# A change to a kernel

A Trainium2 kernel in Tile. Each change is traced through the code before it is run; then its result is given, and at the end why.

## The inputs

From the reference program:

~~~python
D_MODEL = 2048
BATCH = 1
SEQ = 512
DEPTH = 1
D_MIX = D_MODEL
NSA_WIDTH = D_MIX // 2
NSA_HEAD_DIM = 64
NSA_HEADS = NSA_WIDTH // NSA_HEAD_DIM
NSA_KV_HEADS = 4
NSA_GROUP = NSA_HEADS // NSA_KV_HEADS
NSA_KV_WIDTH = NSA_KV_HEADS * NSA_HEAD_DIM
CMP_BLOCK = 32
CMP_STRIDE = 16
CMP_HIDDEN = 4 * NSA_HEAD_DIM
SEL_BLOCK = 64
SEL_TOP = 8
SEL_BONUS = 1.0e4
WINDOW = 512
Q_BLOCK = 128
HGRN_WIDTH = D_MIX - NSA_WIDTH
HGRN_HEAD_DIM = 128
HGRN_HEADS = HGRN_WIDTH // HGRN_HEAD_DIM
HGRN_CHUNK = 64
EPS = 1e-6
NEG_INF = -1e30
IN_SPLITS = [NSA_WIDTH] + [NSA_KV_WIDTH] * 6 + [3 * NSA_HEADS, NSA_WIDTH] + [HGRN_WIDTH] * 4
D_IN = sum(IN_SPLITS)
kernel_name = "hymba_nsa_hgrn2_layer"
_drawn_inputs = setup_inputs
def setup_inputs(seed: int = 0) -> dict:
    key = jax.random.key(seed)
    ks = jax.random.split(key, 16)
    nrm = lambda k, shape, s: jax.random.normal(k, shape, dtype=jnp.float32) * s
    gain = lambda k, shape: 1.0 + nrm(k, shape, 0.02)
    return {
        "x": nrm(ks[0], (BATCH, SEQ, D_MODEL), 1.0),
        "norm_in": gain(ks[1], (DEPTH, D_MODEL)),
        "w_in": nrm(ks[2], (DEPTH, D_MODEL, D_IN), D_MODEL ** -0.5),
        "cmp_pe_k": nrm(ks[3], (DEPTH, CMP_BLOCK, NSA_HEAD_DIM), 0.1),
        "cmp_w1_k": nrm(ks[4], (DEPTH, CMP_BLOCK * NSA_HEAD_DIM, CMP_HIDDEN), (CMP_BLOCK * NSA_HEAD_DIM) ** -0.5),
        "cmp_w2_k": nrm(ks[5], (DEPTH, CMP_HIDDEN, NSA_HEAD_DIM), CMP_HIDDEN ** -0.5),
        "cmp_pe_v": nrm(ks[6], (DEPTH, CMP_BLOCK, NSA_HEAD_DIM), 0.1),
        "cmp_w1_v": nrm(ks[7], (DEPTH, CMP_BLOCK * NSA_HEAD_DIM, CMP_HIDDEN), (CMP_BLOCK * NSA_HEAD_DIM) ** -0.5),
        "cmp_w2_v": nrm(ks[8], (DEPTH, CMP_HIDDEN, NSA_HEAD_DIM), CMP_HIDDEN ** -0.5),
        "lower_bounds": nrm(ks[9], (DEPTH + 1, HGRN_WIDTH), 0.1),
        "nsa_out_norm": gain(ks[10], (DEPTH, NSA_WIDTH)),
        "hgrn_out_norm": gain(ks[11], (DEPTH, HGRN_WIDTH)),
        "w_out": nrm(ks[12], (DEPTH, D_MIX, D_MODEL), D_MIX ** -0.5),
        "final_norm": gain(ks[13], (D_MODEL,)),
    }
def setup_inputs(seed=0):
    import zlib
    import numpy as np
    out = dict(_drawn_inputs(seed))
    spreads = {}
    factors = {'norm_in': 2.769,
     'cmp_pe_k': 8.0,
     'nsa_out_norm': 32.608,
     'hgrn_out_norm': 31.459,
     'final_norm': 7.692,
     'cmp_pe_v': 4.57}
    for name, (base, spread) in spreads.items():
        noise = np.random.default_rng([zlib.crc32(name.encode()), seed]).standard_normal(out[name].shape)
        drawn = base * np.exp(spread * noise) if base else spread * noise
        out[name] = __import__('jax').numpy.asarray(drawn.astype(out[name].dtype))
    for name, factor in factors.items():
        out[name] = (out[name] * factor).astype(out[name].dtype)
    return out
~~~

## The kernel

This version passes the check below.

~~~python
from contextlib import ExitStack
import numpy as np
import concourse.bass as bass
import concourse.tile as tile
from concourse import mybir
from concourse._compat import with_exitstack
from concourse.masks import make_identity
FP32 = mybir.dt.float32
F32R = mybir.dt.float32r
I32 = mybir.dt.int32
AF = mybir.ActivationFunctionType
ALU = mybir.AluOpType
AX = mybir.AxisListType
P = 128
S = 512
D = 2048
NT = S // P
NK = D // P
HEADS = 16
GROUPS = 4
DH = 64
HH = 8
EPS = 1e-6
BIG = 1e30
WCOLS = 1024
WBUF = 10
NSLAB = 38
PJ = 4
AHEAD = 2
FILL = (62, 62.5, 62, 41)
KWB = 4
EVA = "AD"
C_Q, C_KC, C_VC, C_KS, C_VS, C_KW, C_VW, C_GT, C_ZA = 0, 1024, 1280, 1536, 1792, 2048, 2304, 2560, 2608
C_QH, C_FH, C_IH, C_ZH = 3632, 4656, 5680, 6704
@with_exitstack
def hymba_layer(ctx: ExitStack, tc: tile.TileContext, x, norm_in, w_in, pe_k, w1_k, w2_k,
                pe_v, w1_v, w2_v, lower_bounds, nsa_norm, hgrn_norm, w_out, final_norm, out):
    nc = tc.nc
    x2 = x.rearrange("b t d -> (b t) d")
    out2 = out.rearrange("b t d -> (b t) d")
    w_in2 = w_in.rearrange("l d c -> (l d) c")
    w_out2 = w_out.rearrange("l d c -> (l d) c")
    const = ctx.enter_context(tc.tile_pool(name="const", bufs=1))
    big = ctx.enter_context(tc.tile_pool(name="big", bufs=1))
    slab = ctx.enter_context(tc.tile_pool(name="slab", bufs=NSLAB))
    small = ctx.enter_context(tc.tile_pool(name="small", bufs=2))
    psum = ctx.enter_context(tc.tile_pool(name="psum", bufs=1, space=bass.MemoryType.PSUM))
    cnt = [0, 0]
    def nm(s):
        cnt[0] += 1
        return f"{s}_{cnt[0]}"
    def sl(dt=FP32):
        return slab.tile([P, 512], dt, name=nm("s"), tag="s")
    def b8(tag, dt=FP32):
        return big.tile([P, 2048], dt, name=nm(tag), tag=tag, bufs=1)
    def b4(tag, bufs, dt=FP32):
        return big.tile([P, WCOLS], dt, name=nm(tag), tag=tag, bufs=bufs)
    def pj():
        return psum.tile([P, 512], FP32, name=nm("pj"), tag="pj", bufs=PJ)
    def ps_lp():
        return psum.tile([P, 512], FP32, name=nm("lp"), tag="lp", bufs=2)
    def ps_tp():
        return psum.tile([P, 512], FP32, name=nm("tp"), tag="tp", bufs=1)
    def ps_ot():
        return psum.tile([P, 512], FP32, name=nm("ot"), tag="ot", bufs=1)
    def sm(n, tag, dt=FP32, bufs=2):
        return small.tile([P, n], dt, name=nm(tag), tag=tag, bufs=bufs)
    def run(*gens):
        st = [[g, t, 0.0] for g, t in gens]
        while st:
            e = min(st, key=lambda e: e[2] / e[1])
            try:
                c = next(e[0])
                e[2] = max([o[2] / o[1] for o in st if o is not e]) * e[1] + 1e-6 if c is None else e[2] + c
            except StopIteration:
                st.remove(e)
    def chain(*gens):
        for g in gens:
            yield from g
    def upto(gen, cost):
        while cost > 0:
            c = next(gen, None)
            if c is None:
                return
            cost -= c
            yield c
    ident = const.tile([P, P], FP32, name="ident")
    make_identity(nc, ident)
    def rsqrt(ss, n, inv, tag, bufs=2):
        a = sm(n, tag + "a", bufs=bufs)
        nc.vector.tensor_scalar(a, ss, inv, EPS, ALU.mult, ALU.add)
        yi = sm(n, tag + "i", I32, bufs=bufs)
        nc.vector.tensor_scalar(yi, a.bitcast(I32), 1, None, ALU.logical_shift_right)
        nc.vector.tensor_scalar(yi, yi, -1, 0x5F3759DF, ALU.mult, ALU.add)
        y = yi.bitcast(FP32)
        t = sm(n, tag + "t", bufs=bufs)
        for _ in range(3):
            nc.vector.tensor_tensor(t, y, y, ALU.mult)
            nc.vector.tensor_tensor(t, t, a, ALU.mult)
            nc.vector.tensor_scalar(t, t, -0.5, 1.5, ALU.mult, ALU.add)
            nc.vector.tensor_tensor(y, y, t, ALU.mult)
        return y
    warm = const.tile([1, 1], FP32, name="warm")
    nc.vector.memset(warm, 0.0)
    nc.scalar.activation(warm, warm, AF.Exp)
    rows_g = const.tile([16, P], FP32, name="rows_g")
    nc.sync.dma_start(out=rows_g, in_=norm_in.rearrange("l (k d) -> (l k) d", d=P))
    def load_raw(src, k0, kt, c0, c, eng=None):
        raw = b4("w", WBUF)[:, 0:kt * c].rearrange("p (k c) -> p k c", k=kt)
        (eng or nc.sync).dma_start(out=raw, in_=src[k0 * P:(k0 + kt) * P, c0:c0 + c].rearrange("(k p) c -> p k c", p=P))
        return raw
    FIRST = ((0, 2), (2, 2), (4, 4), (8, 4), (12, 4))
    xt, first_w = [], []
    for k0, kt in FIRST:
        cs = slice(k0 * P, (k0 + kt) * P)
        first_w.append(load_raw(w_in2, k0, kt, C_KC, 256))
        if kt == 2:
            w = b4("w", WBUF).rearrange("p (t c) -> p t c", t=NT)
            nc.sync.dma_start(out=w, in_=x2[:, cs].rearrange("(t p) c -> p t c", p=P))
            xt.append([w[:, t, :] for t in range(NT)])
        else:
            xt.append([sl() for _ in range(NT)])
            for t in range(NT):
                nc.sync.dma_start(out=xt[-1][t], in_=x2[t * P:(t + 1) * P, cs])
    rows = const.tile([64, P], FP32, name="rows")
    for r0, src in ((0, lower_bounds.rearrange("l (h d) -> (l h) d", d=P)),
                    (16, pe_k.rearrange("l (u i) d -> (l u) (i d)", i=2)),
                    (32, pe_v.rearrange("l (u i) d -> (l u) (i d)", i=2)),
                    (48, nsa_norm.rearrange("l (h d) -> (l h) d", d=P)),
                    (56, hgrn_norm.rearrange("l (h d) -> (l h) d", d=P))):
        nc.sync.dma_start(out=rows[r0:r0 + src.shape[0], :], in_=src)
    colp = ps_tp()
    nc.tensor.transpose(colp[:, 0:16], rows_g, ident[0:16, 0:16])
    col = const.tile([P, 80], FP32, name="col")
    nc.vector.tensor_copy(col[:, 0:16], colp[:, 0:16])
    hT = [[], []]
    for q in range(4):
        for part, tag in enumerate(("hh", "hl")):
            v = b8(f"{tag}{q}", F32R).rearrange("p (k t) -> p k t", k=4)
            hT[part] += [v[:, k, :] for k in range(4)]
    def split(src_ps, g, hi, lo):
        nc.scalar.mul(hi, src_ps, g)
        nc.vector.scalar_tensor_tensor(lo, src_ps, g, hi.bitcast(FP32), ALU.mult, ALU.subtract)
    def x_turn(c):
        k0, kt = FIRST[c]
        for k in range(kt):
            kk = k0 + k
            tps = (ps_lp, ps_tp, pj, ps_lp, ps_ot, pj)[kk % 6]()
            for t in range(NT):
                nc.tensor.transpose(tps[:, t * P:(t + 1) * P], xt[c][t][:, k * P:(k + 1) * P], ident)
            split(tps, col[:, kk:kk + 1], hT[0][kk], hT[1][kk])
    ss_in = const.tile([P, NT, 5], FP32, name="ss_in")
    def x_squares(c):
        n = FIRST[c][1] * P
        for t in range(NT):
            junk = sl()
            nc.scalar.activation(junk[:, 0:n], xt[c][t], AF.Square, accum_out=ss_in[:, t, c:c + 1])
    rs = const.tile([P, 2, NT], FP32, name="rs")
    rs_bc = const.tile([P, 512], FP32, name="rs_bc")
    def x_norm():
        ss = sm(NT, "ss")
        nc.vector.tensor_reduce(ss, ss_in, AX.X, ALU.add)
        nc.vector.tensor_copy(rs[:, 0, :], rsqrt(ss, NT, 1.0 / D, "rx"))
        nc.vector.tensor_scalar(rs[:, 1, :], rs[:, 0, :], 0.5, None, ALU.mult)
        bp = ps_tp()
        for t in range(NT):
            nc.tensor.transpose(bp[:, t * P:(t + 1) * P], rs[:, 0, t:t + 1].broadcast_to([P, P]), ident)
        nc.scalar.copy(rs_bc, bp)
    lbt = const.tile([P, 4, 8], FP32, name="lbt")
    lbB, lbA = lbt[:, 1], lbt[:, 3]
    def consts():
        colp = ps_tp()
        nc.tensor.transpose(colp[:, 0:64], rows, ident[0:64, 0:64])
        nc.vector.tensor_copy(col[:, 16:80], colp[:, 0:64])
        l0, l1 = col[:, 16:24], col[:, 24:32]
        mx = lbt[:, 0]
        nc.vector.tensor_tensor(mx, l0, l1, ALU.max)
        nc.vector.tensor_tensor(lbt[:, 1], l0, mx, ALU.subtract)
        nc.vector.tensor_tensor(lbt[:, 2], l1, mx, ALU.subtract)
        nc.scalar.activation(lbt[:, 1:3], lbt[:, 1:3], AF.Exp)
        nc.vector.tensor_tensor(lbt[:, 2], lbt[:, 2], lbt[:, 1], ALU.add)
        nc.vector.reciprocal(lbt[:, 2], lbt[:, 2])
        nc.vector.tensor_tensor(lbt[:, 0], lbt[:, 1], lbt[:, 2], ALU.mult)
        nc.vector.tensor_scalar(lbB, lbt[:, 0], -0.5, 0.5, ALU.mult, ALU.add)
        nc.vector.tensor_scalar(lbA, lbt[:, 0], 0.5, 0.5, ALU.mult, ALU.add)
    dist = const.tile([P, 512], FP32, name="dist")
    nc.gpsimd.iota(dist, pattern=[[-1, 512]], base=384, channel_multiplier=1,
                   allow_small_or_imprecise_dtypes=True)
    mbias = const.tile([P, 512], FP32, name="mbias")
    nc.gpsimd.memset(mbias, 0.0)
    nc.gpsimd.affine_select(out=mbias, in_=mbias, pattern=[[-1, 512]], compare_op=ALU.is_ge,
                            fill=BIG, base=384, channel_multiplier=1)
    distc = const.tile([P, NT, 32], FP32, name="distc")
    nc.gpsimd.iota(distc, pattern=[[P, NT], [-16, 32]], base=-31, channel_multiplier=1,
                   allow_small_or_imprecise_dtypes=True)
    maskc = const.tile([P, NT, 32], FP32, name="maskc")
    nc.gpsimd.memset(maskc, 0.0)
    nc.gpsimd.affine_select(out=maskc, in_=maskc, pattern=[[P, NT], [-16, 32]], compare_op=ALU.is_ge,
                            fill=BIG, base=-31, channel_multiplier=1)
    keepc = const.tile([P, NT, 32], FP32, name="keepc")
    nc.gpsimd.memset(keepc, 1.0)
    nc.gpsimd.affine_select(out=keepc, in_=keepc, pattern=[[P, NT], [-16, 32]], compare_op=ALU.is_ge,
                            fill=0.0, base=-31, channel_multiplier=1)
    hmf = [sl(), sl()]
    hmask = const.tile([P, 8, 128], I32, name="hmask")
    for m in hmf:
        nc.gpsimd.memset(m, 1.0)
    def window(v, h, step, lo, width):
        nc.gpsimd.affine_select(out=v, in_=v, pattern=[[0, 2], [-step, P // step], [0, h]], compare_op=ALU.is_ge,
                                fill=0.0, base=-lo, channel_multiplier=1)
        nc.gpsimd.affine_select(out=v, in_=v, pattern=[[0, 2], [step, P // step], [0, h]], compare_op=ALU.is_ge,
                                fill=0.0, base=lo + width - 1, channel_multiplier=-1)
    for mi, (h, step, lo, width) in enumerate([(1, 2, 0, 1), (2, 4, 0, 2), (4, 8, 2, 2), (4, 8, 0, 2),
                                               (8, 16, 0, 8), (16, 32, 8, 8), (16, 32, 0, 8)]):
        v = hmf[mi // 4][:, (mi % 4) * P:(mi % 4 + 1) * P]
        window(v.rearrange("p (j b h) -> p j b h", j=2, h=h), h, step, lo, width)
    for i in range(2):
        nc.gpsimd.tensor_copy(hmask[:, 4 * i:4 * i + 4, :].rearrange("p a b -> p (a b)"), hmf[i])
    def load_w(src, k0, kt, c0, c, wt=None, raw=None):
        if raw is None:
            raw = load_raw(src, k0, kt, c0, c)
        if wt is None:
            wt = (b4("w", WBUF, F32R), b4("w", WBUF, F32R))
        hi, lo = [w[:, 0:kt * c].rearrange("p (k c) -> p k c", k=kt) for w in wt]
        nc.scalar.copy(hi, raw)
        nc.vector.tensor_tensor(lo, raw, hi.bitcast(FP32), ALU.subtract)
        return hi, lo
    def first_proj(acc):
        acc += [pj(), pj()]
        nf = len(FIRST)
        def prepare(c):
            w = load_w(w_in2, FIRST[c][0], FIRST[c][1], C_KC, 256, raw=first_w[c])
            x_turn(c)
            return w
        w = prepare(0)
        for c, (k0, kt) in enumerate(FIRST):
            hi, lo = w
            for j in range(2):
                js = slice(j * P, (j + 1) * P)
                for k in range(kt):
                    kk = k0 + k
                    hh, hl = hT[0][kk], hT[1][kk]
                    nc.tensor.matmul(acc[j], hi[:, k, js], hh, start=kk == 0, stop=False)
                    nc.tensor.matmul(acc[j], hi[:, k, js], hl, start=False, stop=False)
                    nc.tensor.matmul(acc[j], lo[:, k, js], hh, start=False, stop=kk == NK - 1)
                if j == 0:
                    if c + 1 < nf:
                        w = prepare(c + 1)
                    x_squares(c)
    def proj_fm(acc, c0, c):
        n = c // P
        kt = min(8, WCOLS // c)
        acc += [pj() for _ in range(n)]
        mm = 0.215 * 3
        for k0 in range(0, NK, kt):
            hi, lo = load_w(w_in2, k0, kt, c0, c)
            for j in range(n):
                for k in range(kt):
                    kk = k0 + k
                    hh, hl = hT[0][kk], hT[1][kk]
                    wh, wl = hi[:, k, j * P:(j + 1) * P], lo[:, k, j * P:(j + 1) * P]
                    nc.tensor.matmul(acc[j], wh, hh, start=kk == 0, stop=False)
                    nc.tensor.matmul(acc[j], wh, hl, start=False, stop=False)
                    nc.tensor.matmul(acc[j], wl, hh, start=False, stop=kk == NK - 1)
                    if k % 4 == 3 or k == kt - 1:
                        yield mm * (k % 4 + 1)
    def proj_tm(acc, src, aT, c0, c, done=None):
        kt = WCOLS // c
        acc += [pj() for _ in range(NT)]
        mm = 0.215 * 3 * c / 512
        groups = [[(k0, min(kt, NK - k0))] for k0 in range(0, NK, kt)]
        if len(groups) > 2:
            groups[-2:] = [groups[-2] + groups[-1]]
        for gr in groups:
            end = sum(gr[-1])
            while end > len(aT[0]):
                yield None
            ws = [load_w(src, k0, n, c0, c) for k0, n in gr]
            for t in range(NT):
                o = acc[t][:, 0:c]
                for (k0, n), (hi, lo) in zip(gr, ws):
                    for k in range(n):
                        kk = k0 + k
                        ah, al = aT[0][kk][:, t * P:(t + 1) * P], aT[1][kk][:, t * P:(t + 1) * P]
                        nc.tensor.matmul(o, ah, hi[:, k, :], start=kk == 0, stop=False)
                        nc.tensor.matmul(o, al, hi[:, k, :], start=False, stop=False)
                        nc.tensor.matmul(o, ah, lo[:, k, :], start=False, stop=kk == NK - 1)
                if done is not None and end == NK:
                    done(t, acc[t])
                yield mm * (end - gr[0][0])
    kc_hi = const.tile([P, P], F32R, name="kc_hi")
    kc_lo = const.tile([P, P], F32R, name="kc_lo")
    vc_bd = [sl() for _ in range(2)]
    for v in vc_bd:
        nc.gpsimd.memset(v, 0.0)
    def blocks(acc, pcol):
        kv = []
        for j in range(2):
            f = sl()
            nc.vector.tensor_tensor(f, acc[j], rs_bc, ALU.mult)
            e, o = sl(), sl()
            nc.sync.dma_start(out=e[0:64, :], in_=f[0:64, :])
            nc.sync.dma_start(out=e[64:128, 0:511], in_=f[0:64, 1:512])
            nc.sync.dma_start(out=o[0:64, :], in_=f[64:128, :])
            nc.sync.dma_start(out=o[64:128, 0:511], in_=f[64:128, 1:512])
            kv += [e, o]
        blk = [sl() for _ in range(4)]
        for uq in range(4):
            b4_ = blk[uq].rearrange("p (u g n) -> p u g n", u=4, g=4)
            nc.gpsimd.memset(b4_[:, :, :, 31:32], 0.0)
            pe = col[:, pcol + uq * 4:pcol + uq * 4 + 4].unsqueeze(2).broadcast_to([P, 4, 31])
            for g in range(4):
                src = kv[g].rearrange("p (n u two) -> p u n two", u=8, two=2)
                n0 = uq // 2
                sv = src[:, (uq % 2) * 4:(uq % 2) * 4 + 4, n0:n0 + 31, 0]
                nc.vector.tensor_tensor(b4_[:, :, g, 0:31], sv, pe, ALU.add)
        return blk
    def compress(blk, w1, w2, is_k):
        w1h = []
        for u0 in range(0, 16, 4):
            w = b4("w", WBUF).rearrange("p (u c) -> p u c", u=4)
            nc.sync.dma_start(out=w, in_=w1[0, u0 * P:(u0 + 4) * P, :].rearrange("(u p) c -> p u c", p=P))
            w1h.append(w)
            if u0 == 0:
                w2t = sl()[:, 0:256].rearrange("p (f a d) -> p f a d", f=2, a=2)
                for a in range(2 if is_k else 1):
                    nc.sync.dma_start(out=w2t[:, :, a, :], in_=w2[0].rearrange("(f p) d -> p f d", p=P))
                h1p = [ps_lp(), ps_lp()]
            for u in range(u0, u0 + 4):
                for hf in range(2):
                    nc.tensor.matmul(h1p[hf][:, 0:P], w[:, u % 4, hf * P:(hf + 1) * P],
                                     blk[u // 4][:, (u % 4) * P:(u % 4 + 1) * P], start=u == 0, stop=u == 15)
            yield 1.7
        h1 = sl()
        a, b = h1[:, 0:256], h1[:, 256:512]
        for hf in range(2):
            nc.scalar.copy(a[:, hf * P:(hf + 1) * P], h1p[hf][:, 0:P])
        nc.vector.tensor_tensor(b, a, a, ALU.mult)
        nc.vector.tensor_scalar(b, b, 0.044715, 1.0, ALU.mult, ALU.add)
        nc.vector.tensor_tensor(b, b, a, ALU.mult)
        nc.scalar.activation(b, b, AF.Tanh, scale=float(np.sqrt(2.0 / np.pi)))
        nc.vector.scalar_tensor_tensor(b, b, 1.0, a, ALU.add, ALU.mult)
        yield 1.0
        cp = ps_tp()
        if is_k:
            for hf in range(2):
                nc.tensor.matmul(cp[:, 0:P], w2t[:, hf].rearrange("p a d -> p (a d)"), b[:, hf * P:(hf + 1) * P],
                                 start=hf == 0, stop=hf == 1)
            nc.scalar.mul(kc_hi, cp[:, 0:P], 0.5)
            nc.vector.scalar_tensor_tensor(kc_lo, cp[:, 0:P], 0.5, kc_hi.bitcast(FP32), ALU.mult, ALU.subtract)
        else:
            br = [sl(), sl()]
            for hf in range(2):
                nc.scalar.copy(br[hf].rearrange("p (g r n) -> p g r n", g=4, r=4),
                               b[:, hf * P:(hf + 1) * P].rearrange("p (g n) -> p g n", g=4).unsqueeze(2)
                               .broadcast_to([P, 4, 4, 32]))
            yield 0.5
            for g in range(4):
                for hf in range(2):
                    nc.tensor.matmul(cp[:, g * DH:(g + 1) * DH], br[hf][:, g * P:(g + 1) * P], w2t[:, hf, 0, :],
                                     start=hf == 0, stop=hf == 1)
            for r in range(4):
                pr = slice(r * 32, (r + 1) * 32)
                for i in range(2):
                    dst = vc_bd[i].rearrange("p (g c) -> p g c", g=2)[pr, :, r * DH:(r + 1) * DH]
                    src = cp[pr, i * P:(i + 1) * P].rearrange("p (g d) -> p g d", g=2)
                    if i:
                        nc.vector.tensor_scalar(dst, src, 0.5, None, ALU.mult)
                    else:
                        nc.scalar.mul(dst, src, 0.5)
        yield 0.5
    def split_dma(acc_ps, scale, dsts):
        f, hi, lo = sl(), sl(F32R), sl(F32R)
        nc.vector.scalar_tensor_tensor(f, acc_ps, scale, rs_bc, ALU.mult, ALU.mult)
        nc.scalar.copy(hi, f)
        nc.vector.tensor_tensor(lo, f, hi.bitcast(FP32), ALU.subtract)
        for dst, half_, part, half in dsts:
            src = (hi, lo)[part]
            nc.sync.dma_start(out=dst[half_ * 64:half_ * 64 + 64, :].bitcast(FP32),
                              in_=src[half * 64:half * 64 + 64, :].bitcast(FP32))
    kd = [[None, None] for _ in range(GROUPS)]
    q2 = [None] * HEADS
    def make_kd(g2, b):
        acc = []
        yield from proj_fm(acc, (C_KS, C_KW)[b] + g2 * P, P)
        if b == 0:
            t = [sl(F32R) for _ in range(4)]
            v = t
        else:
            t = [small.tile([P, 544], F32R, name=nm("kw"), tag="kw", bufs=KWB) for _ in range(4)]
            v = [a[:, 32:544] for a in t]
            for i in range(4):
                g = 2 * g2 + i // 2
                src = (kc_hi, kc_lo)[i % 2]
                nc.gpsimd.tensor_copy(t[i][:, 0:32], src[:, g * 32:(g + 1) * 32].bitcast(FP32))
        split_dma(acc[0], 1.0, [(v[0], 0, 0, 0), (v[0], 1, 0, 0), (v[1], 0, 1, 0), (v[1], 1, 1, 0),
                                (v[2], 0, 0, 1), (v[2], 1, 0, 1), (v[3], 0, 1, 1), (v[3], 1, 1, 1)])
        kd[2 * g2][b], kd[2 * g2 + 1][b] = t[0:2], t[2:4]
    def make_q(p):
        acc = []
        yield from proj_fm(acc, C_Q + p * P, P)
        qe, qo = sl(F32R), sl(F32R)
        split_dma(acc[0], -DH ** -0.5, [(qe, 0, 0, 0), (qe, 1, 1, 0), (qo, 0, 0, 1), (qo, 1, 1, 1)])
        q2[2 * p], q2[2 * p + 1] = qe, qo
    v_tok = [sl() for _ in range(NT)]
    gates = const.tile([P, NT, 48], FP32, name="gates")
    def vs_done(t, acc):
        nc.scalar.mul(v_tok[t][:, 0:256], acc[:, 0:256], rs[:, 0, t:t + 1])
    def vw_done(t, acc):
        nc.scalar.mul(v_tok[t][:, 256:512], acc[:, 0:256], rs[:, 0, t:t + 1])
        nc.scalar.activation(gates[:, t, :], acc[:, 256:304], AF.Tanh, scale=rs[:, 1, t:t + 1])
        nc.vector.tensor_scalar(gates[:, t, :], gates[:, t, :], 0.5, 0.5, ALU.mult, ALU.add)
    o_nsa = [None] * 8
    ycs = {}
    def slope(h):
        return float(np.float32(2.0 ** (-8.0 * (h + 1) / 16)))
    def head_setup(h):
        g, r = h // 4, h % 4
        if h % 2 == 0:
            o_nsa[h // 2] = sl()
        if r == 0:
            ycs[g] = sl()
        yv = ycs[g].rearrange("p (i r n) -> p i r n", i=4, r=4)[:, :, r, :]
        nc.gpsimd.tensor_scalar(yv, distc, slope(h), None, ALU.mult)
        nc.gpsimd.tensor_tensor(yv, yv, maskc, ALU.add)
        bias = sl()
        nc.vector.scalar_tensor_tensor(bias, dist, slope(h), mbias, ALU.mult, ALU.add)
        return {"h": h, "yv": yv, "bias": bias, "ls": sm(8, "ls", bufs=3), "pt": [[None] * 3 for _ in range(2)]}
    def scores(e, i, b):
        h, yv = e["h"], e["yv"]
        n = (i + 1) * P
        qs = q2[h][:, i * P:(i + 1) * P]
        kh, kl = kd[h // 4][b]
        lp = ps_lp()
        w = 32 if b == 1 and i < 3 else 0
        f = 0 if b == 0 or i < 3 else 32
        nc.tensor.matmul(lp[:, 0:n + w], qs, kh[:, f:f + n + w], start=True, stop=False)
        nc.tensor.matmul(lp[:, 0:n + w], qs, kl[:, f:f + n + w], start=False, stop=True)
        if b == 1 and i == 0:
            q3 = q2[h][:, 3 * P:4 * P]
            nc.tensor.matmul(lp[:, 160:192], q3, kh[:, 0:32], start=True, stop=False)
            nc.tensor.matmul(lp[:, 160:192], q3, kl[:, 0:32], start=False, stop=True)
        y = sl()
        mn = sm(1, "mn", bufs=6)
        nc.vector.tensor_tensor_reduce(out=y[:, 0:n], in0=e["bias"][:, 384 - i * P:512], in1=lp[:, w:w + n],
                                       scale=1.0, scalar=3e38, op0=ALU.add, op1=ALU.min, accum_out=mn)
        if b == 1 and i == 0:
            nc.vector.tensor_tensor(yv[:, 0:4:3, :], yv[:, 0:4:3, :],
                                    lp[:, 0:320].rearrange("p (a c) -> p a c", a=2)[:, :, 0:32], ALU.add)
        elif w:
            nc.vector.tensor_tensor(yv[:, i, :], yv[:, i, :], lp[:, 0:32], ALU.add)
        nc.scalar.activation(y[:, 0:n], y[:, 0:n], AF.Exp, bias=mn, scale=-1.0,
                             accum_out=e["ls"][:, 2 * i + b:2 * i + b + 1])
        return y
    def flip(e, i, b, y):
        n = (i + 1) * P
        pt = e["pt"]
        tps = pj()
        for j in range(i + 1):
            nc.tensor.transpose(tps[:, j * P:(j + 1) * P], y[:, j * P:(j + 1) * P], ident)
        if i % 2 == 0:
            for c in range(1 + i // 2):
                pt[b][i // 2 + c] = sl()
        pa_, pb_, pc_ = pt[b]
        if i == 0:
            parts = [(pa_[:, 0:P], tps[:, 0:P])]
        elif i == 1:
            parts = [(pa_[:, P:3 * P], tps[:, 0:2 * P])]
        else:
            q0 = (i - 2) * P
            parts = [(pb_.rearrange("p (j c) -> p j c", j=2)[:, :, q0:q0 + P],
                      tps[:, 0:2 * P].rearrange("p (j c) -> p j c", j=2)),
                     (pc_[:, q0:q0 + (i - 1) * P], tps[:, 2 * P:n])]
        for dst, src in parts:
            cnt[1] += 1
            if EVA[cnt[1] % len(EVA)] == "A":
                nc.scalar.copy(dst, src)
            else:
                nc.vector.tensor_copy(dst, src)
    def weigh(e, i):
        g = e["h"] // 4
        if i == 1:
            e["ot"] = ps_ot()
            steps = [(0, 0, 0, 2), (1, 0, 2, 1)]
        else:
            steps = [(0, 1, 0, 2), (1, 1, 2, 2), (2, 2, 0, 2), (3, 2, 2, 1)]
        for j, pi, o0, w in steps:
            q0 = (i + 1 - w) * P
            for b in range(2):
                nc.tensor.matmul(e["ot"][b * 64:(b + 1) * 64, q0:(i + 1) * P],
                                 v_tok[j][:, b * 256 + g * DH:b * 256 + (g + 1) * DH],
                                 e["pt"][b][pi][:, o0 * P:(o0 + w) * P], start=j == 0, stop=j == i,
                                 skip_group_check=True)
    def head_out(e):
        h, ls = e["h"], e["ls"]
        ots = sl()
        nc.scalar.copy(ots, e["ot"])
        nc.vector.reciprocal(ls, ls)
        lsv = ls.rearrange("p (i b) -> p i b", b=2)
        nc.vector.tensor_tensor(lsv, lsv, gates[:, :, 3 * h + 1:3 * h + 3], ALU.mult)
        yield 0.1
        otk = ps_tp()
        for i in range(NT):
            nc.tensor.transpose(otk[:, i * P:(i + 1) * P], ots[:, i * P:(i + 1) * P], ident)
        tmp = sl()
        nc.vector.tensor_tensor(tmp.rearrange("p (a d) -> p a d", d=DH), otk.rearrange("p (a d) -> p a d", d=DH),
                                ls.unsqueeze(2).broadcast_to([P, 8, DH]), ALU.mult)
        t4 = tmp.rearrange("p (i b d) -> p i b d", i=4, b=2)
        oc = o_nsa[h // 2].rearrange("p (i r d) -> p i r d", i=4, r=2)[:, :, h % 2, :]
        nc.gpsimd.tensor_tensor(oc, t4[:, :, 0, :], t4[:, :, 1, :], ALU.add)
        yield 0.5
    def attention():
        units = [(h, i, b) for h in range(HEADS) for i in range(NT) for b in range(2)]
        es, ys_, late = {}, {}, []
        def step(gen):
            return next(gen, None)
        for u in range(len(units) + AHEAD):
            if u < len(units):
                h, i, b = units[u]
                while q2[h] is None or kd[h // 4][b] is None:
                    yield None
                if h not in es:
                    es[h] = head_setup(h)
                ys_[u] = scores(es[h], i, b)
                yield (0.24, 0.24, 0.33, 0.44)[i]
            v = u - AHEAD
            if v >= 0:
                h, i, b = units[v]
                flip(es[h], i, b, ys_.pop(v))
                yield 0.11 * (i + 1)
                if late:
                    c = next(late[0], None)
                    if c is None:
                        late.pop(0)
                    else:
                        yield c
                if b == 1 and i % 2 == 1:
                    if i == 3:
                        weigh(es[h], 1)
                        weigh(es[h], 3)
                        yield 2.5
                        late.append(head_out(es.pop(h)))
                        if h % 4 == 3:
                            late.append(attn_cmp(h // 4))
        for g in late:
            yield from g
    def attn_cmp(g):
        yc = ycs[g]
        yv = yc.rearrange("p (i r n) -> p i r n", i=4, r=4)
        y3 = yc.rearrange("p (a n) -> p a n", n=32)
        mn = sm(16, "cmn")
        nc.vector.tensor_reduce(mn, y3, AX.X, ALU.min)
        nc.vector.tensor_tensor(y3, y3, mn.unsqueeze(2).broadcast_to([P, 16, 32]), ALU.subtract)
        nc.scalar.activation(yc, yc, AF.Exp, scale=-1.0)
        nc.vector.tensor_tensor(yv, yv, keepc.unsqueeze(2).broadcast_to([P, 4, 4, 32]), ALU.mult)
        lsum = sm(16, "cls")
        nc.vector.tensor_reduce(lsum, y3, AX.X, ALU.add)
        nc.vector.tensor_scalar(lsum, lsum, 1e-30, None, ALU.max)
        nc.vector.reciprocal(lsum, lsum)
        gc = gates[:, :, 12 * g:12 * g + 12].rearrange("p i (r b) -> p i r b", b=3)
        l4 = lsum.rearrange("p (i r) -> p i r", i=4)
        nc.vector.tensor_tensor(l4, l4, gc[:, :, :, 0], ALU.mult)
        nc.vector.tensor_tensor(y3, y3, lsum.unsqueeze(2).broadcast_to([P, 16, 32]), ALU.mult)
        yield 0.5
        tps = ps_tp()
        for i in range(NT):
            nc.tensor.transpose(tps[:, i * P:(i + 1) * P], yc[:, i * P:(i + 1) * P], ident)
        pct = sl()
        nc.scalar.copy(pct, tps)
        yield 0.5
        vb = vc_bd[g // 2][:, (g % 2) * 256:(g % 2 + 1) * 256]
        for i0 in range(0, NT, 2):
            ocp = ps_tp()
            for i in range(2):
                nc.tensor.matmul(ocp[:, i * 256:(i + 1) * 256], pct[:, (i0 + i) * P:(i0 + i + 1) * P], vb,
                                 start=True, stop=True)
            for pr in range(2):
                oc = o_nsa[2 * g + pr].rearrange("p (i c) -> p i c", i=4)[:, i0:i0 + 2, :]
                nc.vector.tensor_tensor(oc, oc, ocp.rearrange("p (i c) -> p i c", i=2)[:, :, pr * P:(pr + 1) * P],
                                        ALU.add)
            yield 0.9
    o_h = [None] * HH
    def hgrn_head(hh, x0, f, vt):
        k, qp = sl(), sl()
        nc.vector.tensor_scalar(f, f, lbB[:, hh:hh + 1], lbA[:, hh:hh + 1], ALU.mult, ALU.add)
        nc.vector.tensor_scalar(k, f, -1.0, 1.0, ALU.mult, ALU.add)
        for jp in range(2):
            nc.vector.tensor_tensor(qp[:, jp * 256:(jp + 1) * 256].rearrange("p (j t) -> p j t", j=2), x0[jp][:, :, 0:P],
                                    f[:, jp * 256:(jp + 1) * 256].rearrange("p (j t) -> p j t", j=2), ALU.mult)
        tt = sl()
        dg = sl()
        yield 0.2
        lv = {"t": f, "off": 0, "h": 1}
        def tot():
            nb = 512 // lv["h"]
            return lv["t"][:, lv["off"]:lv["off"] + nb].rearrange("p (b two) -> p b two", two=2)
        def halves(a, h, side):
            return a.rearrange("p (b two h) -> p b two h", two=2, h=h)[:, :, side, :]
        def right2(a, jp, h):
            return a[:, jp * 256:(jp + 1) * 256].rearrange("p (j b two h) -> p j b two h",
                                                           j=2, two=2, h=h)[:, :, :, 1, :]
        def bc(col_, h):
            return col_.unsqueeze(2).broadcast_to([P, 256 // h, h])
        def up_q():
            h = lv["h"]
            v = halves(qp, h, 1)
            nc.vector.tensor_tensor(v, v, bc(tot()[:, :, 0], h), ALU.mult)
        def up_k():
            h = lv["h"]
            v = halves(k, h, 0)
            nc.vector.tensor_tensor(v, v, bc(tot()[:, :, 1], h), ALU.mult)
        def up_t():
            h = lv["h"]
            tv = tot()
            nb = 512 // h
            off = 0 if h == 1 else lv["off"] + nb
            nc.vector.tensor_tensor(tt[:, off:off + nb // 2], tv[:, :, 0], tv[:, :, 1], ALU.mult)
            lv.update(t=tt, off=off, h=2 * h)
        def mm192(x, sections):
            for jp in range(2):
                lp = ps_lp()
                for j in range(2):
                    jj = 2 * jp + j
                    nc.tensor.matmul(lp[:, j * 192:(j + 1) * 192], k[:, jj * P:(jj + 1) * P], x[jp][:, j, :],
                                     start=True, stop=True)
                lv3 = lp[:, 0:384].rearrange("p (j c) -> p j c", j=2)
                for c, w, mi, h in sections:
                    src = lv3[:, :, c:c + w]
                    if mi is None:
                        nc.vector.tensor_tensor(dg[:, jp * 256:(jp + 1) * 256].rearrange("p (j t) -> p j t", j=2),
                                                src, ident.unsqueeze(1).broadcast_to([P, 2, P]), ALU.mult)
                    else:
                        nc.vector.copy_predicated(
                            right2(dg, jp, h), hmask[:, mi, :].rearrange("p (j b h) -> p j b h", j=2, h=h),
                            src.rearrange("p j (b h) -> p j b h", h=h))
        for jp in range(2):
            nc.gpsimd.tensor_copy(x0[jp][:, :, P:192].unsqueeze(3), right2(qp, jp, 1))
        mm192(x0, [(0, P, None, 1), (P, 64, 0, 1)])
        yield 1.3
        for mi, h in ((1, 2), (4, 8)):
            while lv["h"] < h:
                up_q()
                up_k()
                up_t()
            x = [sl()[:, 0:384].rearrange("p (j c) -> p j c", j=2) for _ in range(2)]
            for jp in range(2):
                nc.scalar.copy(x[jp][:, :, 0:64].rearrange("p j (b h) -> p j b h", h=h), right2(qp, jp, h))
            up_q()
            tb = tot()[:, :, 1].rearrange("p (j c two) -> p j c two", j=4, two=2)[:, :, :, 0]
            for jp in range(2):
                nc.scalar.copy(x[jp][:, :, 64:128].rearrange("p j (b h) -> p j b h", h=2 * h), right2(qp, jp, 2 * h))
                nc.vector.tensor_tensor(
                    x[jp][:, :, 128:192].rearrange("p j (b h) -> p j b h", h=2 * h), right2(qp, jp, 2 * h),
                    tb[:, 2 * jp:2 * jp + 2, :].unsqueeze(3).broadcast_to([P, 2, 32 // h, 2 * h]), ALU.mult)
            mm192(x, [(0, 64, mi, h), (64, 64, mi + 1, 2 * h), (128, 64, mi + 2, 2 * h)])
            up_k()
            up_t()
            yield 1.3
        while lv["h"] < 32:
            up_q()
            up_k()
            up_t()
        lp = ps_tp()
        for j in range(NT):
            for s in range(2):
                b0 = j * P + s * 64
                nc.tensor.matmul(lp[s * 64:s * 64 + 32, j * 32:(j + 1) * 32], k[:, b0:b0 + 32], qp[:, b0 + 32:b0 + 64],
                                 start=True, stop=True)
        d5 = dg.rearrange("p (j a w) -> p j a w", j=4, w=32)
        for s in range(2):
            nc.scalar.copy(d5[s * 64:s * 64 + 32, :, 2 * s + 1, :],
                           lp[s * 64:s * 64 + 32, 0:P].rearrange("p (j w) -> p j w", j=4))
        up_q()
        up_k()
        up_t()
        lp = ps_tp()
        for j in range(NT):
            nc.tensor.matmul(lp[0:64, j * 64:(j + 1) * 64], k[:, j * P:j * P + 64], qp[:, j * P + 64:j * P + 128],
                             start=True, stop=True)
        nc.vector.tensor_copy(dg.rearrange("p (j t) -> p j t", j=4)[0:64, :, 64:128],
                              lp[0:64, 0:256].rearrange("p (j w) -> p j w", j=4))
        up_q()
        up_k()
        up_t()
        yield 1.2
        off = lv["off"]
        tps = ps_tp()
        for j in range(3):
            nc.tensor.transpose(tps[:, j * P:(j + 1) * P], k[:, j * P:(j + 1) * P], ident)
        kt = sl()
        nc.scalar.copy(kt[:, 0:384], tps[:, 0:384])
        yield 0.6
        def v(j):
            return vt[j][:, (hh % 4) * P:(hh % 4 + 1) * P]
        sp = ps_lp()
        for j in range(3):
            nc.tensor.matmul(sp[:, j * P:(j + 1) * P], kt[:, j * P:(j + 1) * P], v(j), start=True, stop=True)
        st = sl()
        nc.scalar.copy(st[:, 0:P], sp[:, 0:P])
        for j in (1, 2):
            nc.vector.scalar_tensor_tensor(st[:, j * P:(j + 1) * P], st[:, (j - 1) * P:j * P], tt[:, off + j:off + j + 1],
                                           sp[:, j * P:(j + 1) * P], ALU.mult, ALU.add)
        yield 0.7
        op = ps_ot()
        for i in range(NT):
            ob = op[:, i * P:(i + 1) * P]
            nc.tensor.matmul(ob, dg[:, i * P:(i + 1) * P], v(i), start=True, stop=i == 0)
            if i:
                nc.tensor.matmul(ob, qp[:, i * P:(i + 1) * P], st[:, (i - 1) * P:i * P], start=False, stop=True)
        o = sl()
        nc.scalar.copy(o, op)
        o_h[hh] = o
        yield 1.5
    hq, hf_, hv = {}, {}, {}
    def hgrn_v(c):
        hv[c] = [sl() for _ in range(NT)]
        def done(t, acc):
            nc.scalar.mul(hv[c][t], acc, rs[:, 0, t:t + 1])
        yield from proj_tm([], w_in2, hT, C_IH + c * 512, 512, done)
    def hgrn_qf(c):
        hq[c], hf_[c] = [], []
        acc = []
        yield from proj_fm(acc, C_QH + c * 256, 256)
        for a in range(2):
            x0 = [sl()[:, 0:384].rearrange("p (j c) -> p j c", j=2) for _ in range(2)]
            for jp in range(2):
                cs = slice(jp * 256, (jp + 1) * 256)
                nc.vector.tensor_tensor(x0[jp][:, :, 0:P], acc[a][:, cs].rearrange("p (j t) -> p j t", j=2),
                                        rs_bc[:, cs].rearrange("p (j t) -> p j t", j=2), ALU.mult)
            hq[c].append(x0)
        acc = []
        yield from proj_fm(acc, C_FH + c * 256, 256)
        for a in range(2):
            f = sl()
            nc.vector.tensor_tensor(f, acc[a], rs_bc, ALU.mult)
            nc.scalar.activation(f, f, AF.Tanh, scale=0.5)
            hf_[c].append(f)
    mT = [[], []]
    def gate_chunk(zc, o_list, nh, sz):
        nh4 = 4 * nh
        d = P // nh
        ss = sm(4 * nh4, "oss")
        for a, o in enumerate(o_list):
            sq = sl()
            nc.scalar.activation(sq, o, AF.Square)
            nc.vector.tensor_reduce(ss[:, a * nh4:(a + 1) * nh4], sq.rearrange("p (a d) -> p a d", a=nh4),
                                    AX.X, ALU.add)
        yield 1.0
        rstd = rsqrt(ss, 4 * nh4, 1.0 / d, "ro")
        r4 = rstd.rearrange("p (a i r) -> p a i r", a=4, i=4)
        nc.vector.tensor_tensor(r4, r4, rs[:, 1, :].unsqueeze(1).unsqueeze(3).broadcast_to([P, 4, 4, nh]), ALU.mult)
        yield 1.0
        if zc < 2:
            m = [[sl(F32R) for _ in range(4)] for _ in range(2)]
        else:
            m = [[t[:, k * 512:(k + 1) * 512] for k in range(4)]
                 for t in (b8(f"hh{zc - 2}", F32R), b8(f"hl{zc - 2}", F32R))]
        def flip_m(a):
            tps = ps_tp()
            for i in range(NT):
                nc.tensor.transpose(tps[:, i * P:(i + 1) * P], o_list[a][:, i * P:(i + 1) * P], ident)
            c = 64 + 4 * zc + a
            split(tps, col[:, c:c + 1], m[0][a], m[1][a])
            mT[0].append(m[0][a])
            mT[1].append(m[1][a])
        for a, o in enumerate(o_list):
            for i in range(NT):
                for r in range(nh):
                    ow = o[:, i * P + r * d:i * P + (r + 1) * d]
                    nc.vector.scalar_tensor_tensor(ow, ow, rstd[:, a * nh4 + i * nh + r:a * nh4 + i * nh + r + 1],
                                                   sz[i][:, a * P + r * d:a * P + (r + 1) * d], ALU.mult, ALU.mult)
            yield 1.5
            if a:
                flip_m(a - 1)
                yield 0.5
        flip_m(3)
    def z_proj(c0, sz):
        def done(t, acc):
            th = sl()
            nc.scalar.activation(th, acc, AF.Tanh, scale=rs[:, 1, t:t + 1])
            nc.vector.scalar_tensor_tensor(th, th, 1.0, acc, ALU.add, ALU.mult)
            sz.append(th)
        yield from proj_tm([], w_in2, hT, c0, 512, done)
    KC, VC = [], []
    with tc.manual_schedule(engines={mybir.EngineType.PE, mybir.EngineType.Activation, mybir.EngineType.DVE}):
        first_proj(KC)
    consts()
    x_norm()
    kblk = blocks(KC, 32)
    run((proj_fm(VC, C_VC, 256), 1))
    run((proj_tm([], w_in2, hT, C_VS, 256, vs_done), 21), (compress(kblk, w1_k, w2_k, True), 10))
    vblk = blocks(VC, 48)
    run((chain(proj_tm([], w_in2, hT, C_VW, 304, vw_done), make_kd(0, 0), make_kd(0, 1), make_q(0)), 56),
        (compress(vblk, w1_v, w2_v, False), 20))
    fill = [make_q(1), make_q(2), make_kd(1, 0), make_q(3), make_kd(1, 1)] + [make_q(p) for p in range(4, 8)]
    run((attention(), 160), (chain(*fill, hgrn_qf(0)), 135))
    run((hgrn_v(0), 41))
    sz = [[] for _ in range(4)]
    fill = chain(hgrn_qf(1), hgrn_v(1), hgrn_qf(2), hgrn_qf(3), z_proj(C_ZA, sz[0]), z_proj(C_ZA + 512, sz[1]))
    for c, t in enumerate(FILL):
        run((chain(*[hgrn_head(2 * c + a, hq[c][a], hf_[c][a], hv[c // 2]) for a in range(2)]), 17),
            (upto(fill, t), t))
    run((fill, 41), (gate_chunk(0, o_nsa[0:4], 2, sz[0]), 10.5))
    run((z_proj(C_ZH, sz[2]), 41), (gate_chunk(1, o_nsa[4:8], 2, sz[1]), 10.5))
    run((z_proj(C_ZH + 512, sz[3]), 41), (gate_chunk(2, o_h[0:4], 1, sz[2]), 10.5))
    ys = [[None] * 4 for _ in range(NT)]
    yss = const.tile([P, NT, 5], FP32, name="yss")
    fns = []
    def out_done(c):
        def done(t, acc):
            y = sl()
            nc.sync.dma_start(out=y, in_=x2[t * P:(t + 1) * P, c * 512:(c + 1) * 512])
            nc.vector.tensor_tensor(y, y, acc, ALU.add)
            junk = sl()
            nc.scalar.activation(junk, y, AF.Square, accum_out=yss[:, t, c:c + 1])
            nc.gpsimd.tensor_tensor(y, y, fns[c], ALU.mult)
            ys[t][c] = y
        return done
    def last_weights(lo, hi):
        for i in range(lo, hi):
            if i < 4:
                if i % 2 == 0:
                    pair = b8(f"hh{2 + i // 2}", F32R), b8(f"hl{2 + i // 2}", F32R)
                wt = [a[:, (i % 2) * 1024:(i % 2 + 1) * 1024] for a in pair]
            else:
                wt = None
            last_w.append(load_w(w_out2, 2 * i, 2, 1536, 512, wt))
            yield 1.0
    def last_chunk():
        for t in range(NT):
            y, junk = sl(), sl()
            nc.sync.dma_start(out=y, in_=x2[t * P:(t + 1) * P, 1536:2048])
            ys[t][3] = y
            a, pre = sm(3, "la"), sm(1, "lp")
            for h, cs in enumerate((slice(0, 256), slice(256, 512)) if t == NT - 1 else (slice(0, 512),)):
                acc = pj()
                for k in range(NK):
                    ah, al = mT[0][k][:, t * P:(t + 1) * P], mT[1][k][:, t * P:(t + 1) * P]
                    hi, lo = [w[:, k % 2, cs] for w in last_w[k // 2]]
                    nc.tensor.matmul(acc[:, cs], ah, hi, start=k == 0, stop=False)
                    nc.tensor.matmul(acc[:, cs], al, hi, start=False, stop=False)
                    nc.tensor.matmul(acc[:, cs], ah, lo, start=False, stop=k == NK - 1)
                nc.vector.tensor_tensor(y[:, cs], y[:, cs], acc[:, cs], ALU.add)
                nc.scalar.activation(junk[:, cs], y[:, cs], AF.Square, accum_out=yss[:, t, 3 + h:4 + h])
                last = 3 + h
            nc.vector.tensor_reduce(pre, yss[:, t, 0:last], AX.X, ALU.add)
            nc.vector.tensor_scalar(pre, pre, 1.0 / D, EPS, ALU.mult, ALU.add)
            v, g, u = [a[:, i:i + 1] for i in range(3)]
            nc.vector.tensor_scalar(v, yss[:, t, last:last + 1], 1.0 / D, pre, ALU.mult, ALU.add)
            nc.vector.tensor_scalar(g.bitcast(I32), v.bitcast(I32), 1, None, ALU.logical_shift_right)
            nc.vector.tensor_scalar(g.bitcast(I32), g.bitcast(I32), -1, 0x5F3759DF, ALU.mult, ALU.add)
            nc.vector.tensor_scalar(v, v, -0.5, None, ALU.mult)
            for _ in range(3):
                nc.vector.scalar_tensor_tensor(u, g, g, v, ALU.mult, ALU.mult)
                nc.vector.scalar_tensor_tensor(g, u, 1.5, g, ALU.add, ALU.mult)
            for c in (1, 0, 2, 3):
                y = ys[t][c]
                if c == 3:
                    nc.vector.scalar_tensor_tensor(y, y, g, fns[3], ALU.mult, ALU.mult)
                elif c == 1:
                    nc.vector.tensor_scalar(y, y, g, None, ALU.mult)
                else:
                    nc.scalar.mul(y, y, g)
                nc.sync.dma_start(out=out2[t * P:(t + 1) * P, c * 512:(c + 1) * 512], in_=y)
    last_w = []
    for c in range(3):
        f = sl()
        nc.sync.dma_start(out=f, in_=final_norm.unsqueeze(0)[:, c * 512:(c + 1) * 512].partition_broadcast(P))
        fns.append(f)
        p = proj_tm([], w_out2, mT, c * 512, 512, out_done(c))
        if c == 0:
            run((p, 41), (gate_chunk(3, o_h[4:8], 1, sz[3]), 17))
        elif c == 1:
            run((p, 1))
        else:
            f = sl()
            nc.sync.dma_start(out=f, in_=final_norm.unsqueeze(0)[:, 1536:2048].partition_broadcast(P))
            fns.append(f)
            run((p, 41), (last_weights(0, 4), 5))
            run((last_weights(4, 8), 1))
    last_chunk()
_INS = ["x", "norm_in", "w_in", "cmp_pe_k", "cmp_w1_k", "cmp_w2_k", "cmp_pe_v", "cmp_w1_v", "cmp_w2_v",
        "lower_bounds", "nsa_out_norm", "hgrn_out_norm", "w_out", "final_norm"]
_OUTS = [((1, S, D), "float32")]
def kernel(**inputs):
    import concourse.bacc as _bacc
    from concourse.bass_utils import run_bass_kernel_spmd as _run
    nc = _bacc.Bacc("TRN2", target_bir_lowering=False, num_devices=1)
    arrays, args = {}, []
    for name in _INS:
        a = np.ascontiguousarray(inputs[name])
        arrays[f"in_{name}_dram"] = a
        args.append(nc.dram_tensor(f"in_{name}_dram", a.shape, mybir.dt.from_np(a.dtype), kind="ExternalInput").ap())
    for i, (shape, dtype) in enumerate(_OUTS):
        dt = mybir.dt.from_np(np.dtype(dtype))
        args.append(nc.dram_tensor(f"out_{i}_dram", shape, dt, kind="ExternalOutput").ap())
    with tile.TileContext(nc) as tc:
        hymba_layer(tc, *args)
    r = _run(nc, [arrays], core_ids=[0])
    return r.results[0]["out_0_dram"]
~~~

## The check

Each version is built for the chip and then run in the instruction-level simulator with its race detector on. The run must end, and the outputs must be finite and agree with the reference within bounds. A version can fail by a data race, a semaphore race, a deadlock, NaN or inf, wrong values, a read of memory that it has not written, or a refusal by the build. The simulator fills memory that was never written with NaN and refuses most reads of bytes that still belong to an earlier tile. Tile gives a tile its slot at its first write; tiles of one tag take their slots in the order in which the code first writes them, while other ready work may be reordered; a deadlock over slots is found when the kernel is built.

## Change 1, to the kernel above

~~~diff
--- before.py
+++ after.py
@@ -30,6 +30,7 @@
 FILL = (62, 62.5, 62, 41)
 KWB = 4
 EVA = "AD"
+WARM = 6
 C_Q, C_KC, C_VC, C_KS, C_VS, C_KW, C_VW, C_GT, C_ZA = 0, 1024, 1280, 1536, 1792, 2048, 2304, 2560, 2608
 C_QH, C_FH, C_IH, C_ZH = 3632, 4656, 5680, 6704
 @with_exitstack
@@ -101,27 +102,36 @@
             nc.vector.tensor_tensor(y, y, t, ALU.mult)
         return y
     warm = const.tile([1, 1], FP32, name="warm")
+    rs_bc = const.tile([P, 512], FP32, name="rs_bc")
+    nc.vector.memset(rs_bc[:, 0:P], 0.0)
     nc.vector.memset(warm, 0.0)
-    nc.scalar.activation(warm, warm, AF.Exp)
     rows_g = const.tile([16, P], FP32, name="rows_g")
-    nc.sync.dma_start(out=rows_g, in_=norm_in.rearrange("l (k d) -> (l k) d", d=P))
     def load_raw(src, k0, kt, c0, c, eng=None):
         raw = b4("w", WBUF)[:, 0:kt * c].rearrange("p (k c) -> p k c", k=kt)
         (eng or nc.sync).dma_start(out=raw, in_=src[k0 * P:(k0 + kt) * P, c0:c0 + c].rearrange("(k p) c -> p k c", p=P))
         return raw
-    FIRST = ((0, 2), (2, 2), (4, 4), (8, 4), (12, 4))
+    FIRST = ((0, 1), (1, 1), (2, 2), (4, 4), (8, 4), (12, 4))
     xt, first_w = [], []
     for k0, kt in FIRST:
         cs = slice(k0 * P, (k0 + kt) * P)
-        first_w.append(load_raw(w_in2, k0, kt, C_KC, 256))
-        if kt == 2:
-            w = b4("w", WBUF).rearrange("p (t c) -> p t c", t=NT)
+        if k0 == 0:
+            first_w.append(load_raw(w_in2, k0, kt, C_KC, 256, nc.scalar))
+        if kt <= 2:
+            w = b4("w", WBUF)[:, 0:NT * kt * P].rearrange("p (t c) -> p t c", t=NT)
             nc.sync.dma_start(out=w, in_=x2[:, cs].rearrange("(t p) c -> p t c", p=P))
             xt.append([w[:, t, :] for t in range(NT)])
         else:
             xt.append([sl() for _ in range(NT)])
             for t in range(NT):
                 nc.sync.dma_start(out=xt[-1][t], in_=x2[t * P:(t + 1) * P, cs])
+        if k0:
+            first_w.append(load_raw(w_in2, k0, kt, C_KC, 256, nc.scalar if kt <= 2 else nc.sync))
+        else:
+            nc.sync.dma_start(out=rows_g, in_=norm_in.rearrange("l (k d) -> (l k) d", d=P))
+    nc.scalar.activation(warm, warm, AF.Exp)
+    zp = ps_ot()
+    for i in range(WARM):
+        nc.tensor.matmul(zp[:, 0:P], rs_bc[:, 0:P], rs_bc[:, 0:P], start=True, stop=True)
     rows = const.tile([64, P], FP32, name="rows")
     for r0, src in ((0, lower_bounds.rearrange("l (h d) -> (l h) d", d=P)),
                     (16, pe_k.rearrange("l (u i) d -> (l u) (i d)", i=2)),
@@ -149,14 +159,13 @@
             for t in range(NT):
                 nc.tensor.transpose(tps[:, t * P:(t + 1) * P], xt[c][t][:, k * P:(k + 1) * P], ident)
             split(tps, col[:, kk:kk + 1], hT[0][kk], hT[1][kk])
-    ss_in = const.tile([P, NT, 5], FP32, name="ss_in")
+    ss_in = const.tile([P, NT, 6], FP32, name="ss_in")
     def x_squares(c):
         n = FIRST[c][1] * P
         for t in range(NT):
             junk = sl()
             nc.scalar.activation(junk[:, 0:n], xt[c][t], AF.Square, accum_out=ss_in[:, t, c:c + 1])
     rs = const.tile([P, 2, NT], FP32, name="rs")
-    rs_bc = const.tile([P, 512], FP32, name="rs_bc")
     def x_norm():
         ss = sm(NT, "ss")
         nc.vector.tensor_reduce(ss, ss_in, AX.X, ALU.add)
@@ -853,7 +862,7 @@
             for _ in range(3):
                 nc.vector.scalar_tensor_tensor(u, g, g, v, ALU.mult, ALU.mult)
                 nc.vector.scalar_tensor_tensor(g, u, 1.5, g, ALU.add, ALU.mult)
-            for c in (1, 0, 2, 3):
+            for c in (1, 0, 3, 2):
                 y = ys[t][c]
                 if c == 3:
                     nc.vector.scalar_tensor_tensor(y, y, g, fns[3], ALU.mult, ALU.mult)
@@ -861,7 +870,8 @@
                     nc.vector.tensor_scalar(y, y, g, None, ALU.mult)
                 else:
                     nc.scalar.mul(y, y, g)
-                nc.sync.dma_start(out=out2[t * P:(t + 1) * P, c * 512:(c + 1) * 512], in_=y)
+                q = nc.scalar if t == NT - 1 and c == 2 else nc.sync
+                q.dma_start(out=out2[t * P:(t + 1) * P, c * 512:(c + 1) * 512], in_=y)
     last_w = []
     for c in range(3):
         f = sl()
~~~

### Trace

Step 1. The diff, in order.
- `WARM = 6` is a new constant.
- `rs_bc` (const pool, [P,512] FP32) is declared earlier, and its columns 0:128 get a VectorE memset. The Exp warm-up moves below the loads, and so does the `rows_g` load.
- `FIRST` goes from five chunks (2,2,4,4,4) to six (1,1,2,4,4,4).
- The x load for `kt <= 2` takes a tile of tag "w" with a view of `NT * kt * P` columns. Weight loads of small chunks go to the `nc.scalar` queue, and chunks after the first load x before weights.
- Six matmuls write `zp = ps_ot()`, tag "ot", bufs=1.
- `ss_in` grows from [P,4,5] to [P,4,6].
- `last_chunk` stores in the order 1,0,3,2. The last t's c=2 store is issued from `nc.scalar`.

Step 2. Warm-up matmuls. They read `rs_bc[:, 0:P]` as both operands. The writer is `nc.vector.memset(rs_bc[:, 0:P], 0.0)`, which covers exactly those 128 columns on 128 partitions. Both operands are FP32 in SBUF. The output is 128 fp32 columns, 512 bytes, inside one bank. Each has `start=True, stop=True`. Nothing reads `zp`. The next user of tag "ot" is `x_turn` at kk % 6 == 4, whose four transposes overwrite all 512 columns. The later `nc.scalar.copy(rs_bc, bp)` in `x_norm` writes all 512 columns after these reads, and Tile tracks that write-after-read. Before it, nobody reads columns 128:512. This hunk holds.

Step 3. `rows_g` and the Exp. `rows_g` is read by `nc.tensor.transpose(colp[:, 0:16], rows_g, ...)`, which stands after the loop that now loads it. `warm` is memset before the Exp. Both have their writer first.

Step 4. Chunk coverage. The k ranges are 0, 1, 2-3, 4-7, 8-11, 12-15, together 16 k tiles. For kt=1 the view is [P, 4, 128], and `xt[c][t][:, 0:128]` is in range. For kt=2 the view is 4*2*128 = 1024 columns, the whole tile. `start=kk == 0` falls on chunk 0 and `stop=kk == NK - 1` on chunk 5, so accumulation is intact. `x_squares` writes columns c = 0..5 of `ss_in`, all six, and `tensor_reduce` over X reads all six. The numbers are right.

Step 5. Slots of tag "w": 10, from `WBUF = 10`. The passing version first. Its loads take raw0, x0, raw1, x1, raw2, raw3, raw4, seven tiles. `prepare(0)` takes hi0 and lo0, nine in all. `prepare(1)` takes hi1 as the tenth. Then lo1 needs a freed slot. raw0's only readers are the hi0 copy and the lo0 subtract, both done, so raw0's slot serves lo1. The old version fits exactly.

Step 6. The new version, in first-write order: raw0, x0, x1, raw1, x2, raw2, raw3, raw4, raw5. Here `if k0 == 0` gives one raw and `if k0:` gives five, making six, and `kt <= 2` gives three x tiles. That is nine slots before any compute tile. `prepare(0)` calls `load_w(..., raw=first_w[0])`, which reaches `wt = (b4("w", WBUF, F32R), b4("w", WBUF, F32R))`. `nc.scalar.copy(hi, raw)` first-writes hi0 into slot ten. `nc.vector.tensor_tensor(lo, raw, hi.bitcast(FP32), ALU.subtract)` first-writes lo0, the eleventh tile.

Step 7. Can any of the ten be free when lo0 needs a slot?
- raw0 is read by the very subtract that writes lo0, so it is released only after that instruction.
- hi0 is read by the same subtract and by later matmuls.
- raw1 to raw5 are read by `load_w` for later chunks. Their hi tiles come after lo0 in the tag's order.
- x0 is read by the transposes of `x_turn(0)` and by the Square of `x_squares(0)`.
- x1 and x2 are read by the turns and squares of chunks 1 and 2, which come later still.

Only x0 could possibly be released first, and it is followed further.

Step 8. Release of x0. `first_proj` runs inside `tc.manual_schedule(engines={PE, Activation, DVE})`. The body of `manual_schedule` is not printed; the name and engine set point to the written order being kept on those three engines. In written order ScalarE runs: copy hi0, `nc.scalar.mul` of split(0), copy hi1 from `prepare(1)`, split(1)'s mul, then the four Squares of `x_squares(0)`. The call `w = prepare(c + 1)` stands before `x_squares(c)` inside `if j == 0`. So Square(0) is behind the copy that first-writes hi1, the twelfth tile of the tag. Tiles of one tag are first written in code order, so hi1 needs lo0 to have its slot first.

The cycle is: lo0 waits for x0's slot; x0 waits for Square(0) on ScalarE; Square(0) is behind the hi1 copy; hi1 is behind lo0. VectorE is stuck at the lo0 subtract as well, so split(0)'s lo half never runs. `hT[1][0]` then stays unwritten, and the matmuls cannot proceed either.

Step 9. Could the loads come later and leave room? raw5 precedes hi0 in the tag's order, and its DMA needs nothing but a slot, so it takes the ninth. The smaller views do not help, because a slot is a whole tile of [P,1024] whatever slice is used. The x tiles of chunks 3 to 5 are on tag "s", unchanged at 12 tiles, and do not touch this tag. The shortage is one slot at chunk 0, on any timing of the DMAs.

Step 10. Without fixed ScalarE order, would Square(0) escape? It needs only x0's data, a "s" slot and `ss_in`, so a free reordering could run it early. The transposes of x0 need only `ident` and a PSUM tile. The escape therefore depends on ScalarE and PE leaving written order, which the manual block appears to exclude.

Step 11. Tail stores. `y` for c=2 is scaled by `nc.scalar.mul(y, y, g)` and then stored from `nc.scalar`. The Trainium skill's page "DMA: Bandwidth & Descriptors" says ordering comes from completion semaphores rather than the queue; Tile places the wait on the producer. The stored regions are disjoint, and the order 3,2 changes no data. The hunk is sound.

Step 12. Weighing. Operands, coverage and the tail all close. The one fault is the tag "w" count: nine preloaded tiles plus hi0 fill ten slots, and lo0 needs an eleventh while its own instruction still holds raw0. This is met at the first chunk and should be found while slots are assigned at build time. The forecast is a deadlock over slots; the remaining doubt is how strictly the manual block holds the order.

Verdict before the run: it deadlocks (chance of passing: 5 in 100).

### Result

The version deadlocked.

~~~text
DeadlockException: Deadlock detected!
Tile w_43_206 (needed by I-208, InstTensorTensor from kernel.py::235) is waiting for a slot of tag 'w' of pool 'big' (bufs=10); all of that tag's slots are held by w_11_101, w_16_111, w_1_80, w_21_121, w_2_82, w_3_85, w_42_205, w_4_87, w_5_89, w_6_91.
If the tiles on a line above must be live at the same time, raise bufs= for their tag or give some of them another tag.
  line 907, in kernel: with tile.TileContext(nc) as tc:
~~~

## Trying a fix

Steps 6 to 8 found this. Tile w_43_206 is lo0; w_42_205 is hi0, and the other nine named holders are the preloads. Since a one-tile x chunk fills only 512 columns, a slab tile suits x0 and x1 and frees two of the bufs=10 slots.

~~~diff
--- before.py
+++ after.py
@@ -118,5 +118,5 @@
             first_w.append(load_raw(w_in2, k0, kt, C_KC, 256, nc.scalar))
         if kt <= 2:
-            w = b4("w", WBUF)[:, 0:NT * kt * P].rearrange("p (t c) -> p t c", t=NT)
+            w = (sl() if kt == 1 else b4("w", WBUF)).rearrange("p (t c) -> p t c", t=NT)
             nc.sync.dma_start(out=w, in_=x2[:, cs].rearrange("(t p) c -> p t c", p=P))
             xt.append([w[:, t, :] for t in range(NT)])
~~~

Seven preloads remain on tag w; hi0, lo0 and hi1 make ten, lo1 takes raw0's slot, hi2 raw1's, and lo2 one that chunk 0's matmuls release. Later pairs find a finished raw and older pairs. Tag s preloads rise from 12 to 14, with two hmf and two vc_bd tiles making 18 of 38, so the junk tiles fit. No SBUF is added. The remaining risk is a fault behind the deadlock, in the warm-up or the new queues. Chance of passing: 90 in 100.

The patched version passed the check.

The run confirms that moving x0 and x1 to tag `s` ends the deadlock and that no other fault fails the check; the patched version was not run on a chip. The patch cures the fault: fewer tiles claim tag `w`. The six-chunk split and both load queues stay; the price is two slab slots held early. The run did not test the warm-up matmuls, the queue choices or the tail stores alone.

## Why change 1 failed

The rule that decides the case is the stated one: a tile takes its slot at its first write, and tiles of one tag do so in code order. An output therefore needs a slot while its own instruction still holds its input. What kept the first x tile from being released is likely the written order of `x_squares(0)` after `prepare(1)`; the body of `manual_schedule` is not printed. Before the change, 5 + 2 = 7 preloads left three slots for `hi0`, `lo0` and `hi1`.

On a chip. The build stops while the instructions are being ordered, so no program exists and nothing reaches a chip.

The trace in hindsight. The forecast of a deadlock was right. Steps 5 to 8 decided it. One detail of step 1 is false: the `rows_g` load does not move below the loads but stands in the loop's first pass, after chunk 0's x load and before the loads of the other chunks; this does not touch the slot count. The counts of step 4 (16 k tiles, six `ss_in` columns) and step 9 (12 x tiles on tag "s") also recount correctly. Steps 8 and 10 rest on a reading of `manual_schedule`, whose body is not printed. Step 10 also has a false detail: the escape would not need PE to leave the written order. The transposes of the first x tile stand before the matmuls that wait for `lo0`, so only ScalarE would have to run the Squares of `x_squares(0)` ahead of the `hi1` copy. The result settles that the first x tile's slot was not released in time, but not which ordering rule held it. The patched version keeps the warm-up matmuls, the wider `ss_in` and the tail stores, and passes the check, which agrees with steps 2, 4 and 11.

To carry over. When a preload list is split into more chunks, count every tile of the shared tag in first-write order up to the first compute step that frees one; a narrower view still takes a whole slot. Include the output of an instruction that still reads the tile it would need to release.
